# State-space layer and sparse attention, each followed by a gated feed-forward

A Trainium2 kernel in Tile, and a series of changes to it. Each change is traced through the code, then its result is given.

The kernel carries 512 rows of width 1024 through a state-space layer, a gated feed-forward, a sparse-attention layer and a second gated feed-forward. The projections run on TensorE as three products of hi/lo float32r pairs made by `split`, and `seven` forms each 2x2 block product of the feed-forward input with seven block products in place of eight. Vectors in `modc` hold shift, scale and gain columns that `mod` computes from streamed weights beside the other work. Weights arrive by DMA in `rawp`, split weights sit in `wp` (held ones in `b4`), large activations rotate through the 33 slots of `b4`, and sums gather in PSUM tiles `acc`, `seg` and `mi`. Tracked tile accesses order the engines, except that a `manual_schedule` block holds three engines to the written order.

## The inputs

The reference program's inputs, by name, type and shape:

~~~text
x: float32 [1, 512, 1024]
c: float32 [1, 1024]
mod_w: float32 [2, 1024, 6144]
mod_b: float32 [2, 6144]
norm_pre_mix: float32 [2, 1024]
norm_post_mix: float32 [2, 1024]
norm_pre_ffn: float32 [2, 1024]
norm_post_ffn: float32 [2, 1024]
ffn_w_in: float32 [2, 1024, 5632]
ffn_w_out: float32 [2, 2816, 1024]
ssm_w_in: float32 [1, 1024, 5152]
ssm_conv_w: float32 [1, 4, 3072]
ssm_conv_b: float32 [1, 3072]
ssm_dt_bias: float32 [1, 32]
ssm_a_log: float32 [1, 32]
ssm_d: float32 [1, 32]
ssm_norm: float32 [1, 2048]
ssm_w_out: float32 [1, 2048, 1024]
kv_norm: float32 [1024]
kv_mod_w: float32 [1024, 2048]
kv_mod_b: float32 [2048]
w_kv: float32 [1024, 1536]
cmp_pos_k: float32 [32, 64]
cmp_w1_k: float32 [2048, 256]
cmp_w2_k: float32 [256, 64]
cmp_pos_v: float32 [32, 64]
cmp_w1_v: float32 [2048, 256]
cmp_w2_v: float32 [256, 64]
nsa_w_q: float32 [1, 1024, 1072]
nsa_w_o: float32 [1, 1024, 1024]
~~~

## The kernel

This version passes the check below. Parts that the changes do not touch are left out, as marked.

~~~python
from contextlib import ExitStack
import numpy as np
import concourse.bass as bass
import concourse.tile as tile
from concourse import mybir
from concourse._compat import with_exitstack
F32 = mybir.dt.float32
F32R = mybir.dt.float32r
BF16 = mybir.dt.bfloat16
I32 = mybir.dt.int32
AF = mybir.ActivationFunctionType
OP = mybir.AluOpType
AX = mybir.AxisListType
P = 128
S = 512
D = 1024
DFF = 2816
KD = D // P
KF = DFF // P
DI = 2048
KI = DI // P
EPS = 1e-6
NEG = -1.0e30
N_ACC = 2
MODS_SSM = (0, 0, 0, 4, 8)
MODS_IN = (*range(40, 48), *range(96, 112), *range(48, 54))
MODS_OUT = (tuple(range(54, 88)), tuple(range(88, 96)))
PLAIN = 5
FULL = [slice(0, S)]
HALVES = [slice(0, S // 2), slice(S // 2, S)]
def run(steps):
    for _ in steps:
        pass
class Weights:
    def __init__(self, kern, dram, start=0):
        self.kern, self.dram = kern, dram
        self.unit, self.skip, self.left = start // 8, start % 8, 0
        self.queue = []
    def prefetch(self):
        self.queue.append(self.kern.split_unit(self.dram[self.unit]))
        self.unit += 1
    def next(self, count=1):
        if self.left == 0:
            if not self.queue:
                self.prefetch()
            self.hi, self.lo = self.queue.pop(0)
            self.left, self.skip = 8 - self.skip, 0
        i = 8 - self.left
        self.left -= count
        assert self.left >= 0
        return (self.hi[:, i * P:(i + count) * P], self.lo[:, i * P:(i + count) * P])
    def held(self):
        assert self.left == 0
        hi, lo = self.kern.split_unit(self.dram[self.unit], held=True)
        self.unit += 1
        return [(hi[:, i * P:(i + 1) * P], lo[:, i * P:(i + 1) * P]) for i in range(8)]
class Late:
    def __init__(self, kern):
        self.kern, self.flat, self.made = kern, [], {}
    def add(self, x):
        self.flat.append(x)
    def __len__(self):
        return len(self.flat)
    def __getitem__(self, k):
        if k not in self.made:
            m = self.kern.big(dt=F32R)
            self.kern.split(m[:, 0], m[:, 1], self.flat[k])
            self.made[k] = (m[:, 0], m[:, 1])
        return self.made[k]
class Kernel:
    def __init__(self, ctx, tc, a):
        self.tc, self.nc, self.a = tc, tc.nc, a
        pool = lambda name, bufs=1, **kw: ctx.enter_context(tc.tile_pool(name=name, bufs=bufs, **kw))
        self.const = pool("const")
        self.rawp = pool("rawp", 4)
        self.wp = pool("wp", 6)
        self.t2 = pool("t2", 8)
        self.b4 = pool("b4", 33)
        self.small = pool("small", 2)
        self.psum = pool("psum", 3, space=bass.MemoryType.PSUM)
        self.dram = pool("dram", 1, space=bass.MemoryType.DRAM)
    def acc(self):
        return self.psum.tile([P, 512], F32, name="acc", bufs=N_ACC)
    def seg(self):
        return self.psum.tile([P, 512], F32, name="seg", bufs=6 - N_ACC)
    def banks(self, n, i=0):
        if n == 2:
            return [self.acc(), self.acc()] if i == 0 else [self.seg(), self.seg()]
        return [self.acc() for _ in range(min(n, N_ACC))] + [self.seg() for _ in range(n - N_ACC)]
    def mi(self):
        return self.psum.tile([P, 512], F32, name="mi", bufs=2)
    def tmp(self, shape=(P, 512), dt=F32):
        return self.t2.tile(list(shape), dt, name="t2")
    def big(self, shape=(P, 2, 512), dt=F32):
        return self.b4.tile(list(shape), dt, name="b4")
    def split(self, hi, lo, src, bias=None):
        nc = self.nc
        if bias is None:
            nc.scalar.activation(hi, src, AF.Copy)
            nc.vector.tensor_tensor(out=lo, in0=src, in1=hi.bitcast(F32), op=OP.subtract)
        else:
            nc.scalar.activation(hi, src, AF.Identity, bias=bias)
            nc.vector.scalar_tensor_tensor(out=lo, in0=src, scalar=bias, in1=hi.bitcast(F32),
                                           op0=OP.add, op1=OP.subtract)
    def split_unit(self, dram, held=False):
        nc = self.nc
        raw = self.rawp.tile([P, 1024], F32, name="raw")
        nc.sync.dma_start(raw, dram)
        if held:
            hi, lo = self.big((P, 1024), F32R), self.big((P, 1024), F32R)
        else:
            hi, lo = (self.wp.tile([P, 1024], F32R, name="w") for _ in range(2))
        self.split(hi, lo, raw)
        return hi, lo
    def mm3(self, ps, wh, wl, xh, xl, start, stop, more=False):
        nc = self.nc
        nc.tensor.matmul(ps, wh, xh, start=start, stop=False, skip_group_check=more)
        nc.tensor.matmul(ps, wh, xl, start=False, stop=False, skip_group_check=more)
        nc.tensor.matmul(ps, wl, xh, start=False, stop=stop, skip_group_check=more)
    def linear(self, weights, x, ps=None):
        ps = self.acc() if ps is None else ps
        for k, (xh, xl) in enumerate(x):
            wh, wl = weights.next()
            self.mm3(ps, wh, wl, xh, xl, k == 0, k == len(x) - 1)
        return ps
    def product(self, ps, x, w, start):
        for k in range(4):
            ks = slice(k * P, (k + 1) * P)
            self.mm3(ps, w[:, 0, ks], w[:, 1, ks], x[k][0], x[k][1], start and k == 0, k == 3, more=True)
    def factors(self, h, x, ks):
        nc = self.nc
        part = lambda k0, sl: [(h[k][0][:, sl], h[k][1][:, sl]) for k in range(k0 + ks, k0 + ks + 2)]
        for name, k0, sl in (("a11", 0, HALVES[0]), ("a12", 4, HALVES[0]), ("a22", 4, HALVES[1])):
            x.setdefault(name, []).extend(part(k0, sl))
        u = {}
        for name, k0, sl in (("11", 0, HALVES[0]), ("21", 0, HALVES[1]), ("22", 4, HALVES[1]), ("12", 4, HALVES[0])):
            u[name] = self.tmp((P, 2, 256))
            for k, (hi, lo) in enumerate(part(k0, sl)):
                nc.vector.tensor_tensor(out=u[name][:, k], in0=hi.bitcast(F32), in1=lo.bitcast(F32), op=OP.add)
        s1, s2, s3 = (self.tmp((P, 2, 256)) for _ in range(3))
        nc.vector.tensor_tensor(out=s1, in0=u["22"], in1=u["21"], op=OP.subtract)
        nc.vector.scalar_tensor_tensor(out=s2, in0=s1, scalar=-1.0, in1=u["11"], op0=OP.mult, op1=OP.subtract)
        nc.vector.tensor_tensor(out=s3, in0=u["11"], in1=u["21"], op=OP.subtract)
        nc.vector.scalar_tensor_tensor(out=u["12"], in0=u["12"], scalar=-1.0, in1=s2, op0=OP.mult, op1=OP.subtract)
        def done(name, s):
            t = self.big((P, 2, 2, 256), F32R)
            self.split(t[:, 0], t[:, 1], s)
            x.setdefault(name, []).extend((t[:, 0, k], t[:, 1, k]) for k in range(2))
        done("s2", s2)
        done("s3", s3)
        done("s1", s1)
        yield
        done("s4", u["12"])
    def rights(self, dram, i):
        nc = self.nc
        xr, yr = (self.rawp.tile([P, 1024], F32, name="raw") for _ in range(2))
        t2, t3, t4 = (self.st.tile([P, 512], F32, name="st") for _ in range(3))
        nc.sync.dma_start(xr, dram[i])
        nc.sync.dma_start(yr, dram[i + 1])
        nc.sync.dma_start(t3, dram[i][:, 512:1024])
        nc.gpsimd.dma_start(xr[:, 512:1024], dram[i][:, 0:512], accum_op=OP.add)
        nc.gpsimd.dma_start(t3, dram[i + 1][:, 512:1024], accum_op=OP.add)
        b11, t1, b21, b22 = xr[:, 0:512], xr[:, 512:1024], yr[:, 0:512], yr[:, 512:1024]
        nc.gpsimd.tensor_tensor(out=t2, in0=b22, in1=t1, op=OP.add)
        nc.gpsimd.tensor_tensor(out=t4, in0=b21, in1=t2, op=OP.add)
        out = {}
        for name, src in (("b11", b11), ("b21", b21), ("t2", t2), ("t3", t3), ("t1", t1), ("b22", b22), ("t4", t4)):
            out[name] = (lambda src=src: self.split_half(src))
        return out
    def seven(self, dram, units, x, done, first):
        nc = self.nc
        late = None
        for i in list(units) + [None]:
            if i is not None:
                w = first if i == units[0] else self.rights(dram, i)
                one, two = self.acc(), self.seg()
                pa, pb = self.tmp(), self.tmp((P, 256))
                b1, b2, b3 = one[:, 0:256], two[:, 0:256], two[:, 256:512]
                self.product(b1, x["a11"], w["b11"](), True)
                nc.scalar.activation(pa[:, 0:256], b1, AF.Copy)
                self.product(b3, x["a12"], w["b21"](), True)
                nc.vector.tensor_tensor(out=pa[:, 0:256], in0=pa[:, 0:256], in1=b3, op=OP.add)
            if late is not None:
                j, lw, l1, l2, la, lb = late
                self.product(l1, x["s4"], lw["b22"](), False)
                self.product(l2, x["a22"], lw["t4"](), False)
                nc.vector.tensor_tensor(out=la[:, 256:512], in0=la[:, 256:512], in1=l2, op=OP.add)
                done(j, la, lb, l1)
                late = None
            if i is not None:
                self.product(b1, x["s2"], w["t2"](), False)
                nc.scalar.activation(pa[:, 256:512], b1, AF.Copy)
                self.product(b2, x["s3"], w["t3"](), True)
                self.product(b1, x["s1"], w["t1"](), False)
                nc.scalar.activation(pb, b1, AF.Copy)
                nc.vector.tensor_tensor(out=pb, in0=pb, in1=b2, op=OP.add)
                late = (i, w, b1, b2, pa, pb)
    def split_half(self, src):
        w = self.wp.tile([P, 2, 512], F32R, name="w")
        self.split(w[:, 0], w[:, 1], src)
        return w
    def linear_start(self, weights, x, count, parts):
        pss = self.banks(count)
        ws = [weights.held() for _ in range(count)]
        for sl in parts:
            for ps, w in zip(pss, ws):
                for k, (xh, xl) in enumerate(x):
                    self.mm3(ps[:, sl], w[k][0], w[k][1], xh[:, sl], xl[:, sl], k == 0, k == len(x) - 1)
        return pss
    def mod(self, n, raw=None):
        nc = self.nc
        raw = self.rawp.tile([P, 1024], F32, name="raw") if raw is None else raw
        nc.sync.dma_start(raw, self.a["mod"][n])
        nc.vector.scalar_tensor_tensor(out=raw, in0=raw, scalar=1.0, in1=self.cs, op0=OP.mult, op1=OP.mult,
                                       accum_out=self.modc[:, n:n + 1])
        if n < 16 or n % 8 == 7:
            first = n if n < 16 else n - 7
            cols = self.modc[:, first:n + 1]
            nc.vector.tensor_tensor(out=cols, in0=cols, in1=self.col("mod_b", first, n + 1 - first), op=OP.add)
    def mod_cols(self, first):
        return self.modc[:, first:first + KD]
    def col(self, name, i=0, n=1):
        o = VEC[name][0] + i
        return self.vec[:, o:o + n]
    def scale_cols(self, gain, mod0, plus):
        o = self.const.tile([P, KD], F32, name=f"sc_{gain[0]}_{gain[1]}")
        self.nc.vector.scalar_tensor_tensor(out=o, in0=self.mod_cols(mod0), scalar=float(plus),
                                            in1=self.col(gain[0], gain[1], KD), op0=OP.add, op1=OP.mult)
        return o
    def rsqrt(self, sums, n):
        nc = self.nc
        w = sums.shape[-1]
        v = self.small.tile([P, 4], F32, name="v")[:, 0:w]
        nc.vector.tensor_scalar(v, sums, -0.5 / n, -0.5 * EPS, op0=OP.mult, op1=OP.add)
        y0 = self.small.tile([P, 4], I32, name="y0")[:, 0:w]
        nc.vector.tensor_scalar(y0, v.bitcast(I32), -0.5, 519526879.0, op0=OP.mult, op1=OP.add)
        y = y0.bitcast(F32)
        t = self.small.tile([P, 4], F32, name="t")[:, 0:w]
        for i in range(3):
# ... lines 240 to 245 left out
            y2 = self.small.tile([P, 4], F32, name="y2")[:, 0:w]
# ... lines 247 to 249 left out
    def rstd(self, sums, n):
        nc = self.nc
        ps = self.mi()
        for t in range(4):
            nc.tensor.matmul(ps[:, t:t + 1], sums[:, t * P:(t + 1) * P], self.ones[:, 0:1], start=True, stop=True)
        y = self.rsqrt(ps[:, 0:4], n)
        ps = self.mi()
        for t in range(4):
            nc.tensor.transpose(ps[:, t * P:(t + 1) * P], y[:, t:t + 1].to_broadcast([P, P]), self.ident)
        return ps
    def unit_rows(self, x, out):
        nc = self.nc
        n = len(x)
        s = self.small.tile([P, 4], F32, name="sx", bufs=4)[:, 0:n]
        for t in range(n):
            if t % 2 and n > 2:
                nc.vector.scalar_tensor_tensor(out=out[t], in0=x[t], scalar=1.0, in1=x[t], op0=OP.mult, op1=OP.mult,
                                               accum_out=s[:, t:t + 1])
            else:
                nc.scalar.activation(out[t], x[t], AF.Square, accum_out=s[:, t:t + 1])
        rs = self.rsqrt(s, D)
        for t in range(n):
# ... lines 272 to 275 left out
    def turned(self, xn, k, count=1):
        ps = self.mi()
        n = len(xn)
        for j in range(count):
            for t in range(n):
                at = (j * n + t) * P
                self.nc.tensor.transpose(ps[:, at:at + P], xn[t][:, (k + j) * P:(k + j + 1) * P], self.ident)
        return [ps[:, j * n * P:(j + 1) * n * P] for j in range(count)]
    def modulate(self, h, src, scale, shift, k, sl):
        nc = self.nc
        u = self.tmp((P, sl.stop - sl.start))
        if k % 2:
            nc.vector.tensor_scalar(u, src, scale[:, k:k + 1], shift[:, k:k + 1], op0=OP.mult, op1=OP.add)
        else:
            nc.scalar.activation(u, src, AF.Identity, scale=scale[:, k:k + 1], bias=shift[:, k:k + 1])
        self.split(h[k][0][:, sl], h[k][1][:, sl], u)
    def rows(self, cols):
        nc = self.nc
        o = self.big((P, D))
        for i in range(2):
            ps = self.mi()
            for j in range(4):
                nc.tensor.transpose(ps[:, j * P:(j + 1) * P], cols[:, 4 * i + j:4 * i + j + 1].to_broadcast([P, P]),
                                    self.ident)
            nc.scalar.activation(o[:, i * 512:(i + 1) * 512], ps, AF.Copy)
        return o
    def pairs(self, n):
        out = []
        for _ in range(n):
            t = self.big(dt=F32R)
            out.append((t[:, 0], t[:, 1]))
        return out
    def mm3_rows(self, ps, x, t, wh, wl, start, stop):
        nc = self.nc
        ts = slice(t * P, (t + 1) * P)
        nc.tensor.matmul(ps, x[0][:, ts], wh, start=start, stop=False)
        nc.tensor.matmul(ps, x[0][:, ts], wl, start=False, stop=False)
        nc.tensor.matmul(ps, x[1][:, ts], wh, start=False, stop=stop)
    def project_out(self, dram, x, x_src, gain, x_dst, first=None, after=None, mods=(), held=()):
        nc = self.nc
        nk = len(x)
        row = None if callable(gain) else self.rows(gain)
        sq = self.small.tile([P, 2, 4], F32, name="sq")
        yg = [None] * 4
        def evacuate(ps, t, c):
            junk = self.tmp()
            nc.scalar.activation(junk, ps, AF.Square, accum_out=sq[:, c, t:t + 1])
            if yg[t] is None:
                yg[t] = self.big((P, D))
            cs = slice(512 * c, 512 * c + 512)
            nc.vector.tensor_tensor(out=yg[t][:, cs], in0=ps, in1=row[:, cs], op=OP.mult)
        cols = [0, 1]
        if first is not None:
            cols = [1]
            weights = Weights(self, dram)
            pss = first
            for k in range(nk):
                wh, wl = weights.next(4)
                for t in range(4):
                    self.mm3_rows(pss[t], x[k], t, wh, wl, k == 0, k == nk - 1)
                if k < len(mods):
                    self.mod(mods[k])
                if k == nk // 2 and row is None:
                    row = self.rows(gain())
            mods = mods[nk:]
            for t in range(4):
                evacuate(pss[t], t, 0)
        xin = self.load_x(x_src)
        held = list(held)
        for i in range(2):
            if first is not None:
                weights = Weights(self, dram, 4 * nk)
            elif i == 0:
                held += [self.split_unit(dram[k], held=True) for k in range(len(held), nk)]
            ts = [2 * i, 2 * i + 1]
            pss = self.banks(2, i) if first is not None else self.banks(4, i)
            apart = nk if held else 6
            kept = []
            for k in range(nk):
                for ci, c in enumerate(cols):
                    if held:
                        wh, wl = (w[:, 512 * c:512 * c + 512] for w in held[k])
                    else:
                        wh, wl = weights.next(4)
                    if k >= nk - apart:
                        kept.append((k, ci, wh, wl))
                        continue
                    for t in ts:
                        self.mm3_rows(pss[2 * ci + t - ts[0]], x[k], t, wh, wl, k == 0, k == nk - 1)
                if mods and k % 4 == 0:
                    self.mod(mods[0])
                    mods = mods[1:]
            for t in ts:
                for k, ci, wh, wl in kept:
                    self.mm3_rows(pss[2 * ci + t - ts[0]], x[k], t, wh, wl, k == 0, k == nk - 1)
                for ci, c in enumerate(cols):
                    evacuate(pss[2 * ci + t - ts[0]], t, c)
            for part in ([t] for t in ts) if after is None else [ts]:
                lo, hi = part[0], part[-1] + 1
                s = self.small.tile([P, 2], F32, name="s")[:, 0:hi - lo]
                nc.vector.tensor_tensor(out=s, in0=sq[:, 0, lo:hi], in1=sq[:, 1, lo:hi], op=OP.add)
                rs = self.rsqrt(s, D)
                for t in part:
                    for cs in [slice(0, D)] if after is not None else [slice(0, 512), slice(512, D)]:
                        nc.vector.scalar_tensor_tensor(out=xin[t][:, cs], in0=yg[t][:, cs], scalar=rs[:, t - lo:t - lo + 1],
                                                       in1=xin[t][:, cs], op0=OP.mult, op1=OP.add)
                        nc.sync.dma_start(x_dst[t][:, cs], xin[t][:, cs])
            if after is not None:
                xn = [yg[t] for t in ts]
                self.unit_rows([xin[t] for t in ts], xn)
                after(xn, HALVES[i])
    def constants(self, places, name):
        t = self.big((P, sum(n for _, n in places.values())))
        self.nc.sync.dma_start(t, self.a[name])
        return lambda key: t[:, places[key][0]:places[key][0] + places[key][1]]
    def load_x(self, src):
        out = []
        for t in range(4):
            out.append(self.big((P, D)))
            self.nc.sync.dma_start(out[t], src[t])
        return out
    def x_scratch(self, name):
        return self.dram.tile([4, P, D], F32, name=name)
    def run(self, out):
        nc = self.nc
        a = self.a
        self.vec = self.const.tile([P, NVEC], F32, name="vec")
        self.modc = self.const.tile([P, 112], F32, name="modc")
        self.ident = self.const.tile([P, P], F32, name="ident")
        self.identb = self.const.tile([P, P], BF16, name="identb")
        self.ones = self.const.tile([P, P], F32, name="ones")
        crow = self.rawp.tile([P, D], F32, name="raw")[0:1]
        self.cs = self.big((P, D))
        nc.sync.dma_start(crow, a["c"])
        x = self.load_x(a["x"])
        nc.scalar.dma_start(self.ident, a["ident"])
        nc.scalar.dma_start(self.vec, a["vec"])
        nc.gpsimd.memset(self.ones, 1.0)
        nc.vector.tensor_copy(out=self.identb, in_=self.ident)
        for i in range(2):
            ps = self.mi()
            nc.tensor.matmul(ps, self.ones[0:1, :], crow[:, i * 512:(i + 1) * 512], start=True, stop=True)
            nc.scalar.activation(self.cs[:, i * 512:(i + 1) * 512], ps, AF.Silu)
        xa, xb, xc = (self.x_scratch(n) for n in ("xa", "xb", "xc"))
        h = self.mamba(x, a["x"], xa)
        h = self.ffn(0, h, xa, xb)
        h = self.nsa(h, xb, xc)
        self.ffn(1, h, xc, out)
    def before(self, gain, mod0, keep=None):
        h, scales = [], []
        def after(xn, sl):
            if not h:
                h.extend(self.pairs(KD))
                scales.append(self.scale_cols(gain, mod0 + 8, 1.0))
            scale = scales[0]
            for k in range(0, KD, 2):
                src = self.turned(xn, k, 2)
                for j in range(2):
                    self.modulate(h, src[j], scale, self.mod_cols(mod0), k + j, sl)
                    if keep is not None:
                        self.nc.scalar.activation(keep[k + j][:, sl], src[j], AF.Copy)
        return h, after
    def ffn(self, i, h, x_src, x_dst):
        nc = self.nc
        win = Weights(self, self.a[f"ffn_in{i}"])
        pss = self.linear_start(win, h, 6, HALVES)
        mid = Late(self)
        flat = []
        def tile(f):
            if f % 2 == 0:
                flat.append(self.big())
            return flat[f // 2][:, f % 2]
        def start(f, pa, pb):
            s = self.tmp()
            nc.scalar.activation(s, pa, AF.Silu)
            m = tile(f)
            nc.vector.tensor_tensor(out=m, in0=s, in1=pb, op=OP.mult)
            mid.add(m)
        es = ExitStack()
        self.st = es.enter_context(self.tc.tile_pool(name="seven", bufs=5))
        x, dram, units = {}, self.a[f"ffn_in{i}"], range(2 * PLAIN, 2 * KF, 2)
        mods = [] if i else list(MODS_IN)
        def more():
            if mods:
                self.mod(mods.pop(0), self.big((P, 1024)))
        engines = mybir.EngineType
        with self.tc.manual_schedule(engines={engines.Activation, engines.DVE, engines.Pool}):
            a = self.factors(h, x, 0)
            next(a)
            win.prefetch()
            start(0, *pss[0:2])
            win.prefetch()
            b = self.factors(h, x, 2)
            next(b)
            start(1, *pss[2:4])
            win.prefetch()
            start(2, *pss[4:6])
            run(a)
            win.prefetch()
            run(b)
            pss = [self.linear(win, h) for _ in range(2)]
            first = self.rights(dram, units[0])
            start(3, *pss)
            more()
            more()
            pss = [self.linear(win, h) for _ in range(2)]
            for name in ("b11", "b21"):
                w = first[name]()
                first[name] = lambda w=w: w
            start(4, *pss)
            more()
            more()
        def done(unit, a, b, b1):
            nc.scalar.activation(a, a, AF.Silu)
            m = tile(unit // 2)
            for part, v in ((m[:, 0:256], b1), (m[:, 256:512], b)):
                at = a[:, 0:256] if v is b1 else a[:, 256:512]
                nc.vector.scalar_tensor_tensor(out=part, in0=at, scalar=-1.0, in1=v, op0=OP.mult, op1=OP.mult)
            mid.add(m)
            for _ in range(1 + unit // 2 % 2):
                more()
            if unit in units[-3:-1]:
                mid[units.index(unit) - len(units) + 3]
        with es:
            self.seven(dram, units, x, done, first)
        gain = lambda: self.scale_cols(("post_ffn", 8 * i), 48 * i + 40, 0.0)
        first = [self.seg() for _ in range(4)]
        if i:
            return self.project_out(self.a["ffn_out1"], mid, x_src, gain, x_dst, first, mods=MODS_OUT[1])
        keep = [self.big() for _ in range(KD // 2)]
        keep = [keep[k // 2][:, k % 2] for k in range(KD)]
        h, after = self.before(("kv_norm", 0), 96, keep)
        self.project_out(self.a["ffn_out0"], mid, x_src, gain, x_dst, first, after, MODS_OUT[0])
        return h, keep
    def conv(self, ps, j):
        nc = self.nc
        t = self.tmp()
        nc.scalar.activation(t, ps, AF.Identity, scale=self.col("conv_w", 3 * 24 + j), bias=self.col("conv_b", j))
        for i in (1, 2, 3):
            nc.vector.scalar_tensor_tensor(out=t[:, i:S], in0=ps[:, 0:S - i], scalar=self.col("conv_w", (3 - i) * 24 + j),
                                           in1=t[:, i:S], op0=OP.mult, op1=OP.add)
        return t
    def steps(self, ps, c):
        nc = self.nc
        t = self.tmp((32, 512))
        nc.scalar.activation(t, ps[0:32, :], AF.Identity, bias=self.col("dt_bias")[0:32])
        yield
        pt = self.mi()
        for b in range(4):
            nc.tensor.transpose(pt[:, b * 32:(b + 1) * 32], t[:, b * P:(b + 1) * P], self.ident[0:32, 0:32])
        x, m, e, d, s, z, p = (lambda b: [b[:, i] for i in range(7)])(self.big((P, 7, P)))
        nc.vector.tensor_copy(out=x, in_=pt[:, 0:128])
        nc.vector.tensor_scalar(m, x, 0.0, None, op0=OP.max)
# ... lines 529 to 539 left out
        dt = self.keep.tile([P, 4, 32], F32, name="dt")
        nc.vector.scalar_tensor_tensor(out=dt.rearrange("p b h -> p (b h)"), in0=p, scalar=2.0, in1=m,
                                       op0=OP.mult, op1=OP.add)
        al = self.keep.tile([P, 32], F32, name="al")
# ... lines 544 to 554 left out
        self.tc.keep_in_program_order(nc.tensor.matmul(v[:, 0:4:2], tri, da[:, 0:4:2], start=True, stop=True))
        nc.tensor.matmul(v[:, 1:4:2], tri, da[:, 1:4:2], start=True, stop=False)
        nc.tensor.matmul(v[:, 1:4:2], self.ones, da[:, 0:4:2], start=False, stop=True)
        nc.tensor.matmul(last, self.ones, da[:, 0], start=True, stop=False)
        nc.tensor.matmul(last, self.ones, da[:, 1], start=False, stop=True)
        acs = self.tmp((P, 4, 32))
        nc.vector.tensor_copy(out=acs, in_=v)
        self.nacs = self.keep.tile([P, 4, 32], F32, name="nacs")
        nc.vector.tensor_scalar(self.nacs, acs, -1.0, None, op0=OP.mult)
        self.tdt = self.keep.tile([P, 2, 32], F32, name="tdt")
        for b in range(2):
            nc.vector.tensor_tensor(out=self.tdt[:, b], in0=last, in1=acs[:, b], op=OP.subtract)
        nc.scalar.activation(self.tdt, self.tdt, AF.Exp)
        nc.vector.tensor_tensor(out=self.tdt, in0=self.tdt, in1=dt[:, 0:2], op=OP.mult)
# ... lines 569 to 573 left out
        self.acsd = self.dram.tile([32, S], F32, name="acsd")
        nc.sync.dma_start(self.acsd, at)
        self.dt = dt
    def mamba(self, x, x_src, x_dst):
        nc = self.nc
        with ExitStack() as es:
            self.keep = es.enter_context(self.tc.tile_pool(name="ssm", bufs=1))
# ... lines 581 to 585 left out
            scale = self.const.tile([P, KD], F32, name="sc_first")
# ... lines 587 to 597 left out
            def split_group(g):
                for u in yn[g]:
                    m = self.big(dt=F32R)
                    self.split(m[:, 0], m[:, 1], u)
                    xo.append((m[:, 0], m[:, 1]))
# ... lines 603 to 642 left out
    def gate(self, w, h, out, ps=None):
        ps = self.linear(w, h, ps)
        self.nc.scalar.activation(out, ps, AF.Silu)
        return out
    def exponents(self, hd, c):
        nc = self.nc
        e = self.big((P, 768))
        nc.sync.dma_start(e[:, 0:512], self.acsd[hd:hd + 1, :].to_broadcast([P, 512]))
        v = e[:, 0:512].rearrange("p (k b l) -> p k b l", k=2, b=2)
        mask = c("mask_t")[:, None, :].to_broadcast([P, 2, P])
        nc.gpsimd.tensor_tensor(out=e[:, 512:768].rearrange("p (k l) -> p k l", k=2), in0=v[:, :, 1], in1=mask,
                                op=OP.add)
        nc.gpsimd.tensor_tensor(out=v[:, :, 0], in0=v[:, :, 0], in1=mask, op=OP.add)
        return e
    def ssd(self, g, bt, ct, xs, w, h, c, zs):
# ... lines 658 to 697 left out
        ssq = self.small.tile([P, 512], F32, name="ssq")
# ... lines 699 to 740 left out
    def rope(self, ps, factor, flat, out):
        nc = self.nc
        nc.scalar.activation(flat, ps, AF.Copy, scale=factor)
        yield
        sw = self.tmp()
        nc.vector.stream_shuffle(out=sw, in_=flat, mask=ROT_SWAP)
        nc.gpsimd.tensor_tensor(out=sw, in0=sw, in1=self.sin, op=OP.mult)
        r = self.tmp()
        nc.vector.tensor_tensor(out=r, in0=flat, in1=self.cos, op=OP.mult)
        yield
        nc.vector.tensor_tensor(out=r, in0=r, in1=sw, op=OP.add)
        hl = self.big(dt=F32R)
        nc.scalar.activation(hl[:, 0], r, AF.Copy)
        yield
        nc.vector.tensor_tensor(out=hl[:, 1], in0=r, in1=hl[:, 0].bitcast(F32), op=OP.subtract)
        out(hl)
    def compress_in(self, ps, t, t2):
        nc = self.nc
        d = self.tmp((P, 2, 256))
        nc.scalar.activation(d, ps.rearrange("p (i two) -> p two i", two=2), AF.Copy)
        for i in range(2):
            for par in range(2):
                nc.sync.dma_start(t2[64 * par:64 * par + 64, 2 * t + i], d[64 * i:64 * i + 64, par])
    def compress_blocks(self, t2, which):
        nc = self.nc
        pe = self.col("pe_" + which, 0, 16)
        win = t2.rearrange("p h (c r) -> p r h c", r=8)
        out = []
        for g in range(2):
            hi = self.big((P, 8, 4, 32), F32R)
            lo = self.big((P, 8, 4, 32), F32R)
            nc.gpsimd.memset(hi[:, :, 1:4, 31:32].bitcast(F32), 0.0)
            nc.gpsimd.memset(lo[:, :, 1:4, 31:32].bitcast(F32), 0.0)
            self.split(hi[:, :, :, 0:31], lo[:, :, :, 0:31], win[:, :, :, g:g + 31])
            self.split(hi[:, :, 0, 31], lo[:, :, 0, 31], pe[:, 8 * g:8 * g + 8])
            out += [(hi[:, r].rearrange("p h c -> p (h c)"), lo[:, r].rearrange("p h c -> p (h c)")) for r in range(8)]
        return out
# ... lines 778 to 792 left out
    def nsa(self, came, x_src, x_dst):
        nc = self.nc
        hk, xt = came
        with ExitStack() as es:
            keep = self.keep = es.enter_context(self.tc.tile_pool(name="att", bufs=1))
            c = self.constants(CST_A, "cst_a")
            self.mask_q = keep.tile([P, P], BF16, name="mask_q")
            nc.vector.tensor_copy(out=self.mask_q, in_=c("mask_q"))
            rot = self.big()
            self.cos, self.sin = rot[:, 0], rot[:, 1]
            nc.sync.dma_start(self.cos, self.a["cos"])
            nc.sync.dma_start(self.sin, self.a["sin"])
            w2 = keep.tile([P, 2, 192], F32, name="w2")
            nc.sync.dma_start(w2, self.a["cmp2"])
            kc = keep.tile([P, 4, 64], F32, name="kc")
            nc.gpsimd.memset(kc, 0.0)
            w = Weights(self, self.a["kv"])
            pss = self.linear_start(w, hk, 6, HALVES)
            tile = lambda: pss.pop(0) if pss else self.linear(w, hk)
            t2 = {}
            for which in "kv":
                t2[which] = self.big((P, 4, 256))
                for t in range(2):
                    self.compress_in(tile(), t, t2[which])
            ks = [[self.big(dt=F32R) for _ in range(2)] for _ in range(4)]
            for br in range(2):
                for t in range(2):
                    def spread(hl, br=br, t=t):
                        for i in range(2):
                            for part in range(2):
                                for half in range(2):
                                    nc.sync.dma_start(ks[2 * t + i][part][64 * half:64 * half + 64, br].bitcast(F32),
                                                      hl[64 * i:64 * i + 64, part].bitcast(F32))
                    run(self.rope(tile(), 1.0, self.tmp(), spread))
            blocks = {which: self.compress_blocks(t2[which], which) for which in "kv"}
            pv = self.banks(4)
            for k in range(KD):
                wh, wl = w.next(4)
                for b in range(4):
                    bs = slice(b * P, (b + 1) * P)
                    self.mm3(pv[b], hk[k][0][:, bs], hk[k][1][:, bs], wh, wl, k == 0, k == KD - 1)
            vt = []
            for b in range(4):
                if b % 2 == 0:
                    v2 = self.big()
                nc.scalar.activation(v2[:, b % 2], pv[b], AF.Copy)
                vt.append(v2[:, b % 2])
            scale = self.scale_cols(("pre_mix", 8), 48 + 8, 1.0)
            h = self.pairs(KD)
            for k in range(KD):
                self.modulate(h, xt[k], scale, self.mod_cols(48), k, FULL[0])
# ... lines 844 to 850 left out
            gates = keep.tile([P, 4, 64], F32, name="gates")
# ... lines 852 to 856 left out
            def queries(t):
                if t % 2 == 0:
                    flats[t // 2] = self.big()
                ps = self.acc()
                for k, (xh, xl) in enumerate(h):
                    wh, wl = w.next()
                    self.mm3(ps, wh, wl, xh, xl, k == 0, k == KD - 1)
                    yield
                yield from self.rope(ps, 0.125, flats[t // 2][:, t % 2], lambda hl: qs.update({t: hl}))
            qs = {}
            run(queries(0))
# ... lines 868 to 877 left out
            vc = self.big((P, 4, 2, P))
            nc.gpsimd.memset(vc, 0.0)
            rep = self.big((P, 2, 4, 4, 32))
            for b in range(2):
# ... lines 882 to 896 left out
            def av(t, b):
                if b == order[0]:
                    pos[t] = self.acc()
                self.weigh(pos[t], p.pop((t, b)), vt, t, b, b == order[0])
                if b == order[-1]:
                    nc.tensor.matmul(pos[t], vc[:, t // 2, t % 2], pcs[t // 2], start=False, stop=True,
                                     skip_group_check=True)
                    m = self.big(dt=F32R)
                    self.split(m[:, 0], m[:, 1], pos.pop(t))
                    o.append((m[:, 0], m[:, 1]))
# ... lines 907 to 946 left out
    def compressed(self, flat, kc, gates, kv, c, o):
# ... lines 948 to 960 left out
        m = self.small.tile([P, 16], F32, name="cm")
# ... lines 962 to 967 left out
        d = self.small.tile([P, 4, 4], F32, name="cd")
# ... lines 969 to 979 left out
    def scores(self, q, ks, t, b):
# ... lines 981 to 984 left out
        nm = self.small.tile([P, 4], F32, name="nm", bufs=4)
        d = self.small.tile([P, 4], F32, name="d", bufs=4)
# ... lines 987 to 1014 left out
        return {"p": p, "d": d}
    def normalise(self, unit, gates, t, b):
        nc = self.nc
        d = unit["d"]
        nc.vector.reciprocal(d, d)
        g = gates[:, b, 6 * t:6 * t + 6].rearrange("p (i r) -> p i r", r=3)[:, :, 1:3]
        nc.vector.tensor_tensor(out=d.rearrange("p (i r) -> p i r", r=2), in0=d.rearrange("p (i r) -> p i r", r=2),
                                in1=g, op=OP.mult)
        for i, p in enumerate(unit["p"]):
            nc.vector.tensor_scalar(p, p, d[:, i:i + 1], None, op0=OP.mult)
    def turn_over(self, unit, b, part):
        nc = self.nc
        n = (b + 1) * P
# ... lines 1028 to 1049 left out
        return out
    def weigh(self, po, unit, vt, t, b, first):
        bs = slice(b * P, (b + 1) * P)
        kv = t // 2
        for r in range(2):
            for a in range(b + 1):
                for i in range(2):
                    self.nc.tensor.matmul(po[64 * i:64 * i + 64, bs],
                                          vt[a][:, r * 256 + kv * 64:r * 256 + kv * 64 + 64],
                                          unit["w"][2 * i + r][:, a * P:(a + 1) * P],
                                          start=first and r == 0 and a == 0, stop=True,
                                          skip_group_check=True)
@with_exitstack
def trunk(ctx, tc, a, out):
    Kernel(ctx, tc, a).run(out)
ROT_SWAP = list(range(8, 16)) + list(range(0, 8)) + list(range(16, 32))
def _places(items):
    at, o = {}, 0
    for name, n in items:
        at[name] = (o, n)
        o += n
    return at, o
VEC, NVEC = _places([("mod_b", 112), ("pre_mix", 16), ("post_mix", 16), ("pre_ffn", 16), ("post_ffn", 16),
                     ("kv_norm", 8), ("conv_w", 96), ("conv_b", 24), ("ssm_norm", 16), ("ssm_d", 16),
                     ("dt_bias", 1), ("pe_k", 16), ("pe_v", 16)])
CST_M, _ = _places([("tri", 128), ("mask_t", 128)])
CST_A, _ = _places([("mask_q", 128), ("add_pe", 128), ("cmp_add", 128), ("cmp_ok", 128)])
# ... lines 1077 to 1092 left out
def _cols(v):
    return np.ascontiguousarray(v).reshape(-1, P).T
def _blocks(w, order):
    k, n = w.shape
    b = w.reshape(k // P, P, n // P, P).transpose(0, 2, 1, 3)
    i = np.array(order)
    b = b[i[:, 0], i[:, 1]]
    return np.ascontiguousarray(b.reshape(-1, 8, P, P).transpose(0, 2, 1, 3)).reshape(-1, P, 8 * P)
def _plain(w, tiles=None):
    k, n = w.shape[0] // P, w.shape[1] // P
    return _blocks(w, [(i, j) for j in (range(n) if tiles is None else tiles) for i in range(k)])
def _halves(w):
    return _blocks(w, [(k, n) for c in range(2) for k in range(w.shape[0] // P) for n in range(4 * c, 4 * c + 4)])
def _rows(w, width):
    k, n = w.shape
    per = 1024 // n
    return np.ascontiguousarray(w.reshape(k // P // per, per, P, n).transpose(0, 2, 1, 3)).reshape(-1, P, 1024)
def prepare(i):
# ... lines 1111 to 1118 left out
    vec += [_cols(np.repeat(g["ssm_d"][0], 64)), np.tile(g["ssm_dt_bias"][0], 4)[:, None]]
# ... lines 1120 to 1125 left out
    w = np.concatenate([np.tile(dt, (1, 4)), z, xbc], 1)
# ... lines 1127 to 1151 left out
def kernel(**inputs):
    import concourse.bacc as bacc
    from concourse.bass_utils import run_bass_kernel_spmd
    arrays = {f"in_{k}_dram": v for k, v in prepare(inputs).items()}
    nc = bacc.Bacc("TRN2", target_bir_lowering=False, num_devices=1)
    a = {k[3:-5]: nc.dram_tensor(k, v.shape, F32, kind="ExternalInput").ap() for k, v in arrays.items()}
    out = nc.dram_tensor("out_0_dram", (4, P, D), F32, kind="ExternalOutput").ap()
    with tile.TileContext(nc) as tc:
        trunk(tc, a, out)
    r = run_bass_kernel_spmd(nc, [arrays], core_ids=[0])
    return np.asarray(r.results[0]["out_0_dram"]).reshape(1, S, D)
~~~

## The check

Each version is built for the chip and then run in the instruction-level simulator with its race detector on. The run must end, and the outputs must be finite and agree with the reference within bounds. A version can fail by a data race (a PSUM bank conflict among them), a semaphore race, a deadlock, NaN or inf, wrong values, a read of memory that it has not written, or a refusal by the build. The simulator fills memory that was never written with NaN and refuses most reads of bytes that still belong to an earlier tile. Tile gives a tile its slot at its first write; tiles of one tag take their slots in the order in which the code first writes them, while other ready work may be reordered; a deadlock over slots is found when the kernel is built.

## Change 1, to the kernel above

~~~diff
--- before.py
+++ after.py
@@ -23,8 +23,8 @@
 NEG = -1.0e30
 N_ACC = 2
 MODS_SSM = (0, 0, 0, 4, 8)
-MODS_IN = (*range(40, 48), *range(96, 112), *range(48, 54))
-MODS_OUT = (tuple(range(54, 88)), tuple(range(88, 96)))
+MODS_IN = (*range(40, 48), *range(96, 112), 48, 49)
+MODS_OUT = (tuple(range(50, 88)), tuple(range(88, 96)))
 PLAIN = 5
 FULL = [slice(0, S)]
 HALVES = [slice(0, S // 2), slice(S // 2, S)]
@@ -207,16 +207,16 @@
                 for k, (xh, xl) in enumerate(x):
                     self.mm3(ps[:, sl], w[k][0], w[k][1], xh[:, sl], xl[:, sl], k == 0, k == len(x) - 1)
         return pss
-    def mod(self, n, raw=None):
-        nc = self.nc
-        raw = self.rawp.tile([P, 1024], F32, name="raw") if raw is None else raw
+    def mod(self, n, behind=False):
+        nc = self.nc
+        raw = self.rawp.tile([P, 1024], F32, name="raw")
         nc.sync.dma_start(raw, self.a["mod"][n])
-        nc.vector.scalar_tensor_tensor(out=raw, in0=raw, scalar=1.0, in1=self.cs, op0=OP.mult, op1=OP.mult,
-                                       accum_out=self.modc[:, n:n + 1])
-        if n < 16 or n % 8 == 7:
-            first = n if n < 16 else n - 7
-            cols = self.modc[:, first:n + 1]
-            nc.vector.tensor_tensor(out=cols, in0=cols, in1=self.col("mod_b", first, n + 1 - first), op=OP.add)
+        i = nc.vector.scalar_tensor_tensor(out=raw, in0=raw, scalar=1.0, in1=self.cs, op0=OP.mult, op1=OP.mult,
+                                           accum_out=self.modc[:, n:n + 1])
+        if behind:
+            self.tc.keep_in_program_order(i)
+        nc.vector.tensor_tensor(out=self.modc[:, n:n + 1], in0=self.modc[:, n:n + 1],
+                                in1=self.col("mod_b", n), op=OP.add)
     def mod_cols(self, first):
         return self.modc[:, first:first + KD]
     def col(self, name, i=0, n=1):
@@ -362,7 +362,7 @@
                         continue
                     for t in ts:
                         self.mm3_rows(pss[2 * ci + t - ts[0]], x[k], t, wh, wl, k == 0, k == nk - 1)
-                if mods and k % 4 == 0:
+                if mods and k % 2 == 0:
                     self.mod(mods[0])
                     mods = mods[1:]
             for t in ts:
@@ -455,9 +455,6 @@
         self.st = es.enter_context(self.tc.tile_pool(name="seven", bufs=5))
         x, dram, units = {}, self.a[f"ffn_in{i}"], range(2 * PLAIN, 2 * KF, 2)
         mods = [] if i else list(MODS_IN)
-        def more():
-            if mods:
-                self.mod(mods.pop(0), self.big((P, 1024)))
         engines = mybir.EngineType
         with self.tc.manual_schedule(engines={engines.Activation, engines.DVE, engines.Pool}):
             a = self.factors(h, x, 0)
@@ -476,15 +473,11 @@
             pss = [self.linear(win, h) for _ in range(2)]
             first = self.rights(dram, units[0])
             start(3, *pss)
-            more()
-            more()
             pss = [self.linear(win, h) for _ in range(2)]
             for name in ("b11", "b21"):
                 w = first[name]()
                 first[name] = lambda w=w: w
             start(4, *pss)
-            more()
-            more()
         def done(unit, a, b, b1):
             nc.scalar.activation(a, a, AF.Silu)
             m = tile(unit // 2)
@@ -493,9 +486,8 @@
                 nc.vector.scalar_tensor_tensor(out=part, in0=at, scalar=-1.0, in1=v, op0=OP.mult, op1=OP.mult)
             mid.add(m)
             for _ in range(1 + unit // 2 % 2):
-                more()
-            if unit in units[-3:-1]:
-                mid[units.index(unit) - len(units) + 3]
+                if mods:
+                    self.mod(mods.pop(0), self.big((P, 1024)))
         with es:
             self.seven(dram, units, x, done, first)
         gain = lambda: self.scale_cols(("post_ffn", 8 * i), 48 * i + 40, 0.0)
~~~

The change gives `mod` a `behind` flag, a rawp tile on every call and a per-column bias add, and moves work among `MODS_IN`, `MODS_OUT`, `done` and `project_out`. Two things are to be checked: whether every `modc` column is computed and biased before its reader, and whether the never-written `self.big((P, 1024))` passed as `behind` takes no b4 slot and leads to a valid `keep_in_program_order` call.

`MODS_IN` now has 8 + 16 + 2 = 26 entries. `done` runs for f = 5 to 21: nine odd f make two calls and eight even f one, which is 26. They write 40–47 for `gain`, 96–111 for `before`, and 48, 49. `MODS_OUT[0]` has 38 entries. With `nk` = 22 the first loop takes 50–71, and `k % 2 == 0` allows eleven calls a pass, so the 16 left (72–87) go as 11 and 5. In `ffn(1)` columns 88–95 fall at k = 0 to 7, before `gain()` at k = 11. Each call biases its own column after its multiply, so every column is complete.

`behind` is read only by `if behind:`. The `b4` tile is never written, and a slot comes at the first write, so it takes none. `i` is an instruction, the kind of argument `steps` hands to `keep_in_program_order`. The data sits in `rawp`: at `done` the newest `xr` and `yr` hold two of four slots, and the older pair's last split, `b22`, is already traced. Two slots serve the at most two calls.

Verdict: it passes the check.

Result: the version passed the check.

## Change 2, to the kernel above

~~~diff
--- before.py
+++ after.py
@@ -138,10 +138,10 @@
             for k, (hi, lo) in enumerate(part(k0, sl)):
                 nc.vector.tensor_tensor(out=u[name][:, k], in0=hi.bitcast(F32), in1=lo.bitcast(F32), op=OP.add)
         s1, s2, s3 = (self.tmp((P, 2, 256)) for _ in range(3))
-        nc.vector.tensor_tensor(out=s1, in0=u["22"], in1=u["21"], op=OP.subtract)
-        nc.vector.scalar_tensor_tensor(out=s2, in0=s1, scalar=-1.0, in1=u["11"], op0=OP.mult, op1=OP.subtract)
+        nc.vector.tensor_tensor(out=s1, in0=u["21"], in1=u["22"], op=OP.add)
+        nc.vector.tensor_tensor(out=s2, in0=s1, in1=u["11"], op=OP.subtract)
         nc.vector.tensor_tensor(out=s3, in0=u["11"], in1=u["21"], op=OP.subtract)
-        nc.vector.scalar_tensor_tensor(out=u["12"], in0=u["12"], scalar=-1.0, in1=s2, op0=OP.mult, op1=OP.subtract)
+        nc.gpsimd.tensor_tensor(out=u["12"], in0=u["12"], in1=s2, op=OP.subtract)
         def done(name, s):
             t = self.big((P, 2, 2, 256), F32R)
             self.split(t[:, 0], t[:, 1], s)
~~~

The change rewrites how `factors` forms s1, s2 and the s4 source from `u`, with new operand signs and the last subtraction on gpsimd. Two things are to be checked: whether the signs of s1, s2 and s4 agree with t1 to t4 from `rights` and the sums in `seven` and `done`, and whether the Pool write of `u["12"]` falls after s2 and before `done("s4", u["12"])`.

Write a, b, c, d for `u["11"]`, `u["12"]`, `u["21"]`, `u["22"]` and p, q, r, s for `b11`, the second half of `dram[i]`, `b21`, `b22`. `rights` still forms t1 = p+q, t2 = p+q+s, t3 = q+s, t4 = p+q+r+s. The new lines give s1 = c+d, s2 = c+d−a, s3 = a−c.

`seven` leaves in `pb` the sum a·p + s2·t2 + s1·t1 + s3·t3, which is 2cp + cq + 2dp + 2dq + ds. `done` multiplies by `scalar=-1.0`, so −(cq + ds) is required. The second half of `pa` becomes cp + dr + 2d(p+q+s) where cp + dr is required. With s1 = d−c and s2 = c−d−a these extra terms cancel.

The Pool subtraction reads s2, written by VectorE, and writes `u["12"]` in SBUF; `done("s4", u["12"])` is traced after it. Tracked accesses order all three, so this place holds. All 17 units of `seven` nevertheless carry wrong sums into the feed-forward.

Verdict: it gives wrong values.

Result: the version gave wrong values.

~~~text
output 0 (1, 512, 1024): relative error 9.726e-01 (under 2e-2 is asked for); farthest at (0, 63, 865): -4.392114639282227 for 6.639427661895752
~~~

## Change 3, on top of change 1

~~~diff
--- before.py
+++ after.py
@@ -207,14 +207,12 @@
                 for k, (xh, xl) in enumerate(x):
                     self.mm3(ps[:, sl], w[k][0], w[k][1], xh[:, sl], xl[:, sl], k == 0, k == len(x) - 1)
         return pss
-    def mod(self, n, behind=False):
-        nc = self.nc
-        raw = self.rawp.tile([P, 1024], F32, name="raw")
+    def mod(self, n, raw=None):
+        nc = self.nc
+        raw = self.rawp.tile([P, 1024], F32, name="raw") if raw is None else raw
         nc.sync.dma_start(raw, self.a["mod"][n])
-        i = nc.vector.scalar_tensor_tensor(out=raw, in0=raw, scalar=1.0, in1=self.cs, op0=OP.mult, op1=OP.mult,
-                                           accum_out=self.modc[:, n:n + 1])
-        if behind:
-            self.tc.keep_in_program_order(i)
+        nc.vector.scalar_tensor_tensor(out=raw, in0=raw, scalar=1.0, in1=self.cs, op0=OP.mult, op1=OP.mult,
+                                       accum_out=self.modc[:, n:n + 1])
         nc.vector.tensor_tensor(out=self.modc[:, n:n + 1], in0=self.modc[:, n:n + 1],
                                 in1=self.col("mod_b", n), op=OP.add)
     def mod_cols(self, first):
~~~

The change replaces the `behind` flag of `mod` with an optional `raw` tile and drops the `keep_in_program_order` call, so `done` supplies the DMA destination from b4. Two things are to be checked: whether b4 has a slot for each such `raw` in first-write order beside the `flat` and `mid` tiles, and whether the `modc` multiplies, free of program order, still let every waiting tile be released.

`done` passes a `self.big((P, 1024))`, which the DMA in `mod` now writes, for each of 26 calls, at most two a unit. Beside them `b4` holds `cs`, eight `h`, eight tiles from `factors` and at most eleven `flat` tiles, since f = 20 and 21 share the last. That is 28 of 33, so five slots serve the raws. `done` splits no `mid`; the first `mid` tile is made by `x[k]` in `project_out`, after the last raw in first-write order. By then the `seven` products that read `h` and the `factors` tiles are already traced.

Each multiply waits for its own DMA and for `cs`, written at the start of `run`. It needs no later instruction and no further slot, so it can run whenever its raw has landed, and its end frees the raw. The bias add touches the same `modc` column, so tracked accesses keep it behind the multiply, and `scale_cols` behind both. In `project_out` `raw` is `None`, so those calls use `rawp`, where the same multiply frees the slot. Every waiting tile is released.

Verdict: it passes the check.

Result: the version passed the check.
